# A change to a kernel

A Trainium2 kernel in Tile. Each change is traced through the code before it is run; then its result is given, and at the end why.

## The inputs

From the reference program:

~~~python
D_MODEL = 1024
BATCH = 1
SEQ = 512
DEPTH = 2
HEAD_DIM = 64
ROPE_THETA = 10000.0
NORM_EPS = 1e-6
Q_BLOCK = 128
BIG = 1e9
NSA_HEADS = 8
NSA_KV_GROUPS = 2
NSA_HEADS_PER_GROUP = NSA_HEADS // NSA_KV_GROUPS
CMP_BLOCK = 32
CMP_STRIDE = 16
CMP_HIDDEN = 256
SLC_BLOCK = 64
SLC_TOPK = 16
WINDOW = 512
NSA_WIDTH = NSA_HEADS * HEAD_DIM
NSA_KV_WIDTH = NSA_KV_GROUPS * HEAD_DIM
DIFF_HEADS = 4
DIFF_QK_WIDTH = DIFF_HEADS * 2 * HEAD_DIM
DIFF_V_DIM = 2 * HEAD_DIM
DIFF_WIDTH = DIFF_HEADS * DIFF_V_DIM
SGU_CHUNK = 128
SGU_GROUPS = 4
SGU_WIDTH = 512
SGU_GROUP_DIM = SGU_WIDTH // SGU_GROUPS
N_BRANCHES = 3
BRANCH_WIDTH = 512
D_FF = -(-8 * D_MODEL // (3 * 256)) * 256
IN_SPLITS = [NSA_WIDTH, 6 * NSA_KV_WIDTH, NSA_HEADS * 3,
             DIFF_QK_WIDTH, DIFF_QK_WIDTH, DIFF_WIDTH, 2 * SGU_WIDTH]
D_IN = sum(IN_SPLITS)
IN_OFFSETS = [int(v) for v in np.cumsum(IN_SPLITS)[:-1]]
kernel_name = "hybrid_nsa_diffattn_sgu_block"
~~~

The reference program's inputs, by name, type and shape:

~~~text
x: float32 [1, 512, 1024]
positions: int32 [1, 512]
attn_norm: float32 [2, 1024]
w_in: float32 [2, 1024, 3864]
cmp_pos_k: float32 [2, 32, 64]
cmp_k_w1: float32 [2, 2048, 256]
cmp_k_w2: float32 [2, 256, 64]
cmp_pos_v: float32 [2, 32, 64]
cmp_v_w1: float32 [2, 2048, 256]
cmp_v_w2: float32 [2, 256, 64]
diff_lq1: float32 [2, 64]
diff_lk1: float32 [2, 64]
diff_lq2: float32 [2, 64]
diff_lk2: float32 [2, 64]
diff_subln: float32 [2, 128]
sgu_norm: float32 [2, 512]
sgu_w: float32 [2, 4, 128, 128]
sgu_b: float32 [2, 4, 128]
w_branch_a: float32 [2, 512, 1024]
w_branch_b: float32 [2, 512, 1024]
w_branch_c: float32 [2, 512, 1024]
w_merge: float32 [2, 1024, 3072]
b_merge: float32 [2, 3072]
w_out: float32 [2, 1024, 1024]
ffn_norm: float32 [2, 1024]
w_ffn1: float32 [2, 1024, 2816]
w_ffn3: float32 [2, 1024, 2816]
w_ffn2: float32 [2, 2816, 1024]
final_norm: float32 [1024]
~~~

## The kernel

This version passes the check below. Parts that the changes do not touch are left out, as marked.

~~~python
import math
from contextlib import ExitStack
import numpy as np
import concourse.bass as bass
import concourse.bacc as bacc
import concourse.tile as tile
from concourse import mybir
from concourse.bass_utils import run_bass_kernel_spmd
F32 = mybir.dt.float32
F32R = mybir.dt.float32r
BF16 = mybir.dt.bfloat16
I32 = mybir.dt.int32
AF = mybir.ActivationFunctionType
OP = mybir.AluOpType
PSUM = bass.MemoryType.PSUM
DRAM = bass.MemoryType.DRAM
L, D, S, HD, DFF = 2, 1024, 512, 64, 2816
P, TT, KT, FT = 128, 4, 8, 22
EPS = 1e-6
NEG = -1e30
MAGIC = 12582912.0
QA, KC, VC, KS, VS, KW, VW, GA, QB, KB, VB, UU, VV = (
    0, 512, 640, 768, 896, 1024, 1152, 1280, 1304, 1816, 2328, 2840, 3352)
D_FIN = (10, 17, 31, 34)
D_CMP = (0, 5, 8, 12, 15, 26)
D_ROPE = (2, 11, 16, 19)
D_MX, D_ACT, D_OA, D_XP = (25, 27), (7, 19), (1, 4, 17), 2
D_NORM = (10, 13)
W_NSA, W_DIFF, LAG = 500, 1300, 3
WARM = 12
POOLED = {"g": 512}
(P_AN, P_FN, P_BM, P_SG, P_SUB, P_PK, P_PV, P_FIN) = (0, 8, 16, 40, 44, 45, 61, 77)
NPAR = 85
(C_ID, C_MASK, C_BLK, C_CM, C_VAL, C_TRI, C_FREQ) = (0, 128, 640, 768, 896, 900, 1028)
NCON = 1029
def pair_cols(bases):
    a = np.concatenate([np.arange(b, b + 32) for b in bases])
    return a, a + 32
def chunk_table():
    names = []
    for n in ("KR", "QA0", "QA1", "QB0", "QB1", "KB0", "KB1"):
        names += [(n, "A"), (n, "B")]
    names += [("kc",), ("vc",)] + [("u", m) for m in range(4)]
    t = {n: 1024 for n in names}
    for b in "abc":
        for m in range(8):
            t[("g" + b, m)] = 1024
            t[("b" + b, m)] = 512
    for m in range(8):
        t[("out", m)] = 1024
    for m in range(FT):
        t[("f1", m)] = 1024
        t[("f3", m)] = 1024
    for c in range(22):
        t[("f2", c)] = 1024
    t[("v", 0)] = t[("v", 1)] = 840
    t[("v", 2)] = 560
    for c in range(4):
        t[("vb", c)] = t[("vv", c)] = 1024
        t[("wk", c)] = t[("wv", c)] = 1024
    return {n: (i, w) for i, (n, w) in enumerate(t.items())}
CH = chunk_table()
class Kern:
    def __init__(self, tc, ctx, A):
        self.tc, self.nc, self.A = tc, tc.nc, A
        self.sb = ctx.enter_context(tc.tile_pool(name="sb", bufs=1))
        self.ps = ctx.enter_context(tc.tile_pool(name="ps", bufs=1, space=PSUM))
        self.dr = ctx.enter_context(tc.tile_pool(name="dr", bufs=1, space=DRAM))
        self.pending = []
        self.now = 0
        self.done = set()
        self.order = []
        self.raw, self.split = {}, {}
        self.n_dma = self.n_split = 0
    def t4(self, name, shape, dt=F32):
        return self.sb.tile(shape, dt, name=name, tag="t4", bufs=36)
    def t2(self, name, shape=(P, S), dt=F32):
        return self.sb.tile(list(shape), dt, name=name, tag="t2", bufs=12)
    def small(self, name, n, bufs=4):
        return self.sb.tile([P, n], F32, name=name, tag=name, bufs=bufs)
    def const(self, name, shape, dt=F32, bufs=1):
        return self.sb.tile(list(shape), dt, name=name, tag=name, bufs=bufs)
    def bank(self, tag, shape=(P, S)):
        return self.ps.tile(list(shape), F32, name="ps_" + tag, tag=tag,
                            bufs={"g": 3, "s": 2, "t": 2, "o": 1}[tag])
    def later(self, n, fn, key=None):
        self.pending.append((self.now + n, key, fn))
        self.pending.sort(key=lambda e: e[0])
    def tick(self):
        self.now += 1
        while self.pending and self.pending[0][0] <= self.now:
            self.pending.pop(0)[2]()
    def ensure(self, key=None):
        while any(key is None or p[1] == key for p in self.pending):
            self.pending.pop(0)[2]()
    def index(self, i):
        l, n = self.order[i]
        return l * len(CH) + CH[n][0], CH[n][1]
    def _dma(self, i):
        idx, w = self.index(i)
        t = self.sb.tile([P, 1024], F32, name="wr", tag="wr", bufs=3)
        self.nc.sync.dma_start(t[:, :w], self.A["wst"][idx, :, :w])
        self.raw[i] = (t, w)
    def dma_to(self, i):
        while self.n_dma <= min(i, len(self.order) - 1):
            self._dma(self.n_dma)
            self.n_dma += 1
    def split_to(self, i):
        nc = self.nc
        while self.n_split <= min(i, len(self.order) - 1):
            j = self.n_split
            self.dma_to(j)
            t, w = self.raw.pop(j)
            h = self.sb.tile([P, 1024], F32R, name="wh", tag="wh", bufs=3)
            lo = self.sb.tile([P, 1024], F32R, name="wl", tag="wl", bufs=3)
            cut = w if self.pool_cols == 0 else max(0, w - self.pool_cols)
            nc.scalar.activation(h[:, :w], t[:, :w], AF.Copy)
            for eng, a, b in ((nc.gpsimd, cut, w), (nc.vector, 0, cut)):
                if a < b:
                    eng.tensor_tensor(lo[:, a:b], t[:, a:b], h[:, a:b].bitcast(F32), op=OP.subtract)
            self.split[j] = (h, lo)
            self.n_split += 1
    def chunk(self, i):
        self.split_to(i)
        return self.split[i]
    def ahead(self, i):
        self.dma_to(i + 4)
        self.split_to(i + 2)
    def mm3(self, out, w, x, k, kx, first, last, ts=slice(0, S)):
        nc = self.nc
        (wh, wl), xx = w, x[kx]
        c = slice(k * P, (k + 1) * P)
        nc.tensor.matmul(out, wh[:, c], xx[:, 0, ts], start=first, stop=False)
        nc.tensor.matmul(out, wl[:, c], xx[:, 0, ts], start=False, stop=False)
        nc.tensor.matmul(out, wh[:, c], xx[:, 1, ts], start=False, stop=last)
    def fm(self, i0, evacs, x, K=KT, late=False, hooks=None, tag="g"):
        hooks = hooks or {}
        n = len(evacs)
        outs = [None] * n
        seq = [(m, k) for m in range(n) for k in range(K)]
        if late:
            cuts = late if isinstance(late, tuple) else (K - 1, K)
            seq = [(m, k) for a, b in zip((0,) + cuts, cuts) for m in range(n) for k in range(a, b)]
        for q, (m, k) in enumerate(seq):
            w = self.chunk(i0 + m)
            if outs[m] is None:
                outs[m] = self.bank(tag)
            self.mm3(outs[m], w, x, k, k, k == 0, k == K - 1)
            if (late and ((m == 0 and k == 5) or (m and k == K - 1))) or (not late and k == 3):
                self.ahead(i0 + m)
            if q in hooks:
                hooks[q]()
            if k == K - 1:
                evacs[m](outs[m])
            yield 650
    def tm(self, i0, x, evac, kper, n, cs=None):
        nc = self.nc
        cs = range(-(-KT // kper)) if cs is None else cs
        if cs[0] == 0:
            self.tm_outs = [self.bank(b) for b in "gggo"]
        outs = self.tm_outs
        for c in cs:
            wh, wl = self.chunk(i0 + c - cs[0])
            for t in range(TT):
                ts = slice(t * P, (t + 1) * P)
                o = outs[t][:, :n]
                for k in range(c * kper, min(KT, (c + 1) * kper)):
                    sl = slice((k - c * kper) * n, (k - c * kper + 1) * n)
                    nc.tensor.matmul(o, x[k][:, 0, ts], wh[:, sl], start=(k == 0), stop=False)
                    nc.tensor.matmul(o, x[k][:, 0, ts], wl[:, sl], start=False, stop=False)
                    nc.tensor.matmul(o, x[k][:, 1, ts], wh[:, sl], start=False, stop=(k == KT - 1))
                    yield 650 * n / 512
                if t == 0:
                    self.ahead(i0 + c - cs[0])
                if k == KT - 1:
                    evac(t, outs[t])
    def setup(self):
        nc, A = self.nc, self.A
        self.xT = [self.t4("xT", [P, 2, S]) for _ in range(4)]
        raw = [self.sb.tile([P, 1024], F32, name="wr", tag="wr", bufs=3) for _ in range(2)]
        for j in range(2):
            for k in range(2):
                c = slice(k * S, (k + 1) * S)
                nc.scalar.dma_start(raw[j][:, c], A["wst"][self.index(j)[0], :, c])
        nc.sync.dma_start(self.par[0], A["par"][0])
        for k in range(2):
            nc.sync.dma_start(self.xT[0][:, k, :], A["xT"][0, :, k, :])
        for c in range(1, 4):
            nc.sync.dma_start(self.xT[c], A["xT"][c])
        self.ones = self.const("ones", [P, 2])
        nc.gpsimd.memset(self.ones, 1.0)
        self.mhalf = self.const("mhalf", [P, 4])
        nc.gpsimd.memset(self.mhalf, -0.5)
        nc.scalar.activation(self.ones, self.ones, AF.Identity)
        self.con = self.const("con", [P, NCON])
        warm = self.t2("warm", dt=BF16)
        nc.vector.memset(warm, 0.0)
        wp = self.bank("t")
        for _ in range(WARM):
            nc.tensor.matmul(wp, warm[:, 0:P], warm, start=True, stop=True)
        half = [slice(0, S), slice(S, 2 * S)]
        self.n_dma = 2
# ... lines 203 to 211 left out
        self.xs_d = self.dr.tile([4, P, 2, S], F32, name="xs_d")
        self.first = len(nc.cur_bb.bb.instructions)
        xg = self.xg_new = [self.t4("xg", [P, 2, S], F32R) for _ in range(KT)]
        gcol = lambda k: self.par[0][:, P_AN + k:P_AN + k + 1]
        wh = [self.sb.tile([P, 1024], F32R, name="wh", tag="wh", bufs=3) for _ in range(2)]
        wl = [self.sb.tile([P, 1024], F32R, name="wl", tag="wl", bufs=3) for _ in range(2)]
        def xhi(k):
            nc.scalar.activation(xg[k][:, 0, :], self.xk(k), AF.Identity, scale=gcol(k))
        def xlo(k):
            nc.vector.scalar_tensor_tensor(xg[k][:, 1, :], self.xk(k), gcol(k), xg[k][:, 0, :].bitcast(F32),
                                           op0=OP.mult, op1=OP.subtract)
        def whi(j, s):
            nc.scalar.activation(wh[j][:, s], raw[j][:, s], AF.Copy)
        def wlo(j, s):
            nc.vector.tensor_tensor(wl[j][:, s], raw[j][:, s], wh[j][:, s].bitcast(F32), op=OP.subtract)
# ... lines 227 to 252 left out
    def loads2(self):
        nc, A = self.nc, self.A
        self.pos_t = self.const("pos", [P, P], I32)
        nc.sync.dma_start(self.pos_t, A["pos"])
        nc.sync.dma_start(self.par[1], A["par"][1])
        self.lq = self.t2("lq")
        nc.sync.dma_start(self.lq, bass.AP(tensor=A["lqk"].tensor, offset=A["lqk"].offset,
                                           ap=[[0, P], [1, L * 4 * HD]]))
    def pin(self, first, mark):
        last = {}
        for n, i in enumerate(self.nc.cur_bb.bb.instructions[first:], first):
            if i.engine not in (mybir.EngineType.DVE, mybir.EngineType.Activation, mybir.EngineType.Pool):
                continue
            prev = last.get(i.engine)
            if prev is not None:
                self.tc.add_manual_dep(i, prev.name, mybir.DependencyInfo(
                    mybir.DependencyClass.NoSync, mybir.DependencyReason.DATA), reason="order")
            if n < mark:
                last[i.engine] = i
    def load_x(self, src, c):
        self.xT[c] = self.t4("xT", [P, 2, S])
        self.nc.sync.dma_start(self.xT[c], src[c])
    def xk(self, k):
        return self.xT[k // 2][:, k % 2, :]
    def setup2(self):
# ... lines 278 to 299 left out
        slots = [self.t4("ang", [P, 8, P]) for _ in range(2)]
        used = []
        def sm(name):
            used.append(name)
            return slots[(len(used) - 1) // 8][:, (len(used) - 1) % 8, :]
# ... lines 305 to 318 left out
        yield
        from fractions import Fraction
        pi = Fraction(314159265358979323846264338327950288419716939937510, 10 ** 50)
        c = 1 / (2 * pi)
# ... lines 323 to 332 left out
        def frac(dst, src, mul):
            nc.vector.tensor_scalar(k, src, mul, MAGIC, op0=OP.mult, op1=OP.add)
            nc.vector.tensor_scalar(k, k, MAGIC, None, op0=OP.subtract)
            nc.vector.scalar_tensor_tensor(dst, src, mul, k, op0=OP.mult, op1=OP.subtract)
        first = True
        for j, n in enumerate((2, 2, 1)):
            for i in range(n):
                dst = acc if first else f
                frac(dst, parts[j], cs[i])
                if j == 0 and i == 0:
                    frac(dst, dst, 1.0)
                if not first:
                    nc.vector.tensor_tensor(acc, acc, f, op=OP.add)
                first = False
                yield
        for j, i in ((0, 2), (0, 3), (1, 2), (2, 1), (2, 2)):
# ... lines 349 to 352 left out
        tab_d = self.dr.tile([2, 32, 4, P], F32, name="tab_d")
# ... lines 354 to 371 left out
    def make_xg(self, k, gcol):
        nc = self.nc
        t = self.t4("xg", [P, 2, S], F32R)
        x = self.xk(k)
        nc.scalar.activation(t[:, 0, :], x, AF.Identity, scale=gcol)
        nc.vector.scalar_tensor_tensor(t[:, 1, :], x, gcol, t[:, 0, :].bitcast(F32),
                                       op0=OP.mult, op1=OP.subtract)
        self.square(k)
        self.xg_new[k] = t
    def square(self, k):
        nc = self.nc
        if k == 0:
            self.acc = self.t2("acc")
            nc.scalar.activation(self.acc, self.xk(0), AF.Square)
            return
        sq = self.t2("sq")
        nc.scalar.activation(sq, self.xk(k), AF.Square)
        (nc.vector if k == KT - 1 else nc.gpsimd).tensor_tensor(self.acc, self.acc, sq, op=OP.add)
    def norm_mm(self):
        nc = self.nc
        pt = self.bank("t", [P, 8])
        for t in range(TT):
            nc.tensor.matmul(pt[:, 2 * t:2 * t + 2], self.acc[:, t * P:(t + 1) * P], self.ones,
                             start=True, stop=True)
        self.norm_r(pt[:, 0:8:2])
    def norm_r(self, ss):
        nc = self.nc
        v = self.small("v4", 4, 2)
        self.r4 = self.small("r4", 4, 2)
        self.r4h = self.small("r4h", 4, 2)
        nc.vector.tensor_scalar(v, ss, 1.0 / D, EPS, op0=OP.mult, op1=OP.add)
        nc.gpsimd.tensor_tensor(self.r4, v, self.mhalf, op=OP.pow)
    def norm_bcast(self):
        nc = self.nc
        pt = self.bank("t")
        for t in range(TT):
            nc.tensor.transpose(pt[:, t * P:(t + 1) * P],
                                self.r4[:, t:t + 1].to_broadcast([P, P]), self.ident)
        self.R = self.const("R", [P, S])
        nc.scalar.activation(self.R, pt, AF.Copy)
        nc.gpsimd.tensor_scalar(self.r4h, self.r4, 0.5, None, op0=OP.mult)
    def rot_scale(self):
        nc = self.nc
        self.cosR = self.const("cosR", [P, S])
        self.sinR = self.const("sinR", [P, S])
        nc.gpsimd.tensor_tensor(self.cosR, self.cosT, self.R, op=OP.mult)
        nc.gpsimd.tensor_tensor(self.sinR, self.sinT, self.R, op=OP.mult)
    def gelu_u(self, m):
        def f(ps):
            nc = self.nc
            if m % 2 == 0:
                self.U[m // 2] = self.t4("u", [P, 2, S])
            u = self.U[m // 2][:, m % 2, :]
            nc.vector.tensor_tensor(u, ps, self.R, op=OP.mult)
            nc.scalar.activation(u, u, AF.Gelu_apprx_tanh)
        return f
    def gelu_v(self, t, ps):
        nc = self.nc
        if t % 2 == 0:
            self.V[t] = self.t4("v", [P, 2, S])
            self.V[t], self.V[t + 1] = self.V[t][:, 0, :], self.V[t][:, 1, :]
        v = self.V[t]
        nc.scalar.activation(v, ps, AF.Gelu_apprx_tanh, scale=self.r4[:, t:t + 1])
    def cmp_in(self, which):
        pcol = P_PK if which == "k" else P_PV
        def f(ps):
            nc = self.nc
            xr = self.t4("xr", [P, 2, 264])
            nc.gpsimd.memset(xr[:, :, 256:264], 0.0)
            for g in range(2):
                for lp in range(2):
                    nc.vector.tensor_tensor(xr[64 * lp:64 * lp + 64, g, 0:256],
                                            ps[64 * g:64 * g + 64, lp::2],
                                            self.R[64 * g:64 * g + 64, lp::2], op=OP.mult)
            xp = self.t4("xp", [P, 16, 2, 32])
            pos = self.par[self.l][:, pcol:pcol + 16]
            hi = [self.t4("xh", [P, 8, P], F32R) for _ in range(2)]
            self.X2[which] = hi
            def rest():
                for g in range(2):
                    src = bass.AP(tensor=xr.tensor, offset=xr.offset + g * 264,
                                  ap=[list(xr.ap[0]), [1, 16], [8, 32]])
                    nc.vector.tensor_tensor(xp[:, :, g, :], src,
                                            pos[:, :, None].to_broadcast([P, 16, 32]), op=OP.add)
                for c in range(2):
                    v = xp[:, 8 * c:8 * c + 8].rearrange("p i g n -> p i (g n)")
                    nc.scalar.activation(hi[c][:, :, 0:64], v, AF.Copy)
                    nc.vector.tensor_tensor(hi[c][:, :, 64:128], v, hi[c][:, :, 0:64].bitcast(F32),
                                            op=OP.subtract)
            self.later(D_XP, rest, "X2" + which)
        return f
    def cmp_gemm(self, i0, which, c):
        nc = self.nc
        self.ensure("X2" + which)
        if c == 0:
            self.hid[which] = self.bank("s", [P, 256])
        ps = self.hid[which]
        wh, wl = self.chunk(i0)
        for i in range(4):
            st = self.X2[which][c // 2][:, (c % 2) * 4 + i, :]
            cs = slice(i * 256, (i + 1) * 256)
            nc.tensor.matmul(ps, st, wh[:, cs], start=(c == 0 and i == 0), stop=False)
            nc.tensor.matmul(ps, st, wl[:, cs], start=False, stop=(c == 3 and i == 3))
            if i == 1:
                self.ahead(i0)
# ... lines 477 to 479 left out
        ps = self.hid[which]
# ... lines 481 to 532 left out
    def rope_pair(self, name, raw=None):
        st = {}
        def fa(ps):
            st["A"] = ps
            if raw is not None:
                st["raw"] = self.t4("raw", [P, 2, S])
                self.raw_q[raw] = st["raw"]
                self.nc.scalar.activation(st["raw"][:, 0, :], ps, AF.Copy)
            st["t1"], st["t4"] = self.t2("t1"), self.t2("t4")
            self.nc.vector.tensor_tensor(st["t1"], ps, self.cosR, op=OP.mult)
            self.nc.vector.tensor_tensor(st["t4"], ps, self.sinR, op=OP.mult)
        def fb(ps):
# ... lines 545 to 555 left out
                def hi(p=p, o=o):
                    nc.scalar.activation(p[:, 0, :], o, AF.Copy)
                def lo(p=p, o=o):
                    nc.vector.tensor_tensor(p[:, 1, :], o, p[:, 0, :].bitcast(F32), op=OP.subtract)
                self.later(D_ROPE[0], hi, name)
                self.later(D_ROPE[1], lo, name)
            def out():
                d = self.dr.tile([4, 32, 4, S], F32, name="rp_d", tag="rp_d", bufs=2)
                for j, p in enumerate(pcs):
                    for h in range(4):
                        nc.sync.dma_start(d[j::2, :, h, :].rearrange("a p t -> p a t"),
                                          p[32 * h:32 * h + 32].bitcast(F32))
                st["d"] = d
# ... lines 569 to 589 left out
    def v_evac(self, t, ps):
        nc = self.nc
        r = self.r4[:, t:t + 1]
        src = ps[:, 0:256].rearrange("p (k g d) -> p k g d", k=2, g=2)
        for k in range(2):
            hi = self.V2[k][:, t, :, 0:64]
            nc.scalar.activation(hi, src[:, k], AF.Identity, scale=r)
            nc.vector.scalar_tensor_tensor(self.V2[k][:, t, :, 64:128], src[:, k], r, hi.bitcast(F32),
                                           op0=OP.mult, op1=OP.subtract)
        nc.scalar.activation(self.ga[:, t, :], ps[:, 256:280], AF.Tanh, scale=self.r4h[:, t:t + 1])
        nc.vector.tensor_scalar(self.ga[:, t, :], self.ga[:, t, :], 1.0, 0.5, op0=OP.add, op1=OP.mult)
    def vb_evac(self, t, ps):
        if t % 2 == 0:
            self.Vb[t // 2] = self.t4("vb", [P, 2, S])
        self.nc.scalar.activation(self.Vb[t // 2][:, t % 2, :], ps, AF.Identity, scale=self.r4[:, t:t + 1])
    def sgu_aux(self):
# ... lines 606 to 619 left out
        def norm(t):
            nc.vector.tensor_scalar(self.V[t], self.V[t], rv[:, t:t + 1], None, op0=OP.mult)
        def prod(t):
            ps = self.bank("s", [P, 4, P])
            for g in range(4):
                nc.tensor.matmul(ps[:, g, :], self.V[t][:, g * P:(g + 1) * P], wT[:, g, :],
                                 start=True, stop=True)
            return ps
        def mix(t, ps):
            tmp = self.t2("stmp", (P, 4, P))
            for g in range(4):
                nc.vector.scalar_tensor_tensor(tmp[:, g, :], ps[:, g, :],
                                               self.par[l][:, P_SG + g:P_SG + g + 1], bb[:, g, :],
                                               op0=OP.mult, op1=OP.add)
            for c in range(2):
                nc.gpsimd.tensor_tensor(tmp[:, 2 * c:2 * c + 2, :], tmp[:, 2 * c:2 * c + 2, :],
                                        self.U[c][:, :, t * P:(t + 1) * P], op=OP.mult)
            return tmp
        def split(t, tmp):
            ts = slice(t * P, (t + 1) * P)
            for g in range(4):
                nc.scalar.activation(self.oc[g][:, 0, ts], tmp[:, g, :], AF.Copy)
            for g in range(4):
                nc.vector.tensor_tensor(self.oc[g][:, 1, ts], tmp[:, g, :],
                                        self.oc[g][:, 0, ts].bitcast(F32), op=OP.subtract)
# ... lines 645 to 675 left out
        def s1():
            cm = self.con[:, C_CM:C_CM + P].rearrange("p (t n) -> p t n", t=4)
            for t in range(TT):
                nc.gpsimd.tensor_tensor(st["e"][:, t], st["e"][:, t],
                                        cm[:, t, None, :].to_broadcast([P, 4, 32]), op=OP.add)
        def s2():
            mx = self.small("cmx", 16, 1)
            nc.vector.tensor_reduce(mx, st["e3"], axis=mybir.AxisListType.X, op=OP.max)
            nc.vector.tensor_tensor(st["e3"], st["e3"], mx[:, :, None].to_broadcast([P, 16, 32]),
                                    op=OP.subtract)
            nc.scalar.activation(st["e3"], st["e3"], AF.Exp, scale=0.125)
        def s3():
            sm = self.small("csm", 16, 1)
            nc.vector.tensor_reduce(sm, st["e3"], axis=mybir.AxisListType.X, op=OP.add)
            nc.vector.reciprocal(sm, sm)
            sm3 = sm.rearrange("p (t h) -> p t h", t=4)
            gg = self.ga.rearrange("p t (h b) -> p t h b", b=3)[:, :, 4 * g:4 * g + 4, 0]
            nc.vector.tensor_tensor(sm3, sm3, gg, op=OP.mult)
            val = self.con[:, C_VAL:C_VAL + 4]
            nc.vector.tensor_tensor(sm3, sm3, val[:, :, None].to_broadcast([P, 4, 4]), op=OP.mult)
            nc.vector.tensor_tensor(st["e3"], st["e3"], sm[:, :, None].to_broadcast([P, 16, 32]), op=OP.mult)
        def s4():
            pt = st["pt"] = self.bank("t")
            for t in range(TT):
                nc.tensor.transpose(pt[:, t * P:(t + 1) * P], st["ef"][:, t, :], self.ident)
            pc = self.PcT[g] = self.t4("pcT", [P, 2, S], F32R)
            nc.scalar.activation(pc[:, 0, :], pt, AF.Copy)
        def s5():
            pc = self.PcT[g]
            nc.vector.tensor_tensor(pc[:, 1, :], st["pt"], pc[:, 0, :].bitcast(F32), op=OP.subtract)
        for n, f in zip(D_CMP, (s0, s1, s2, s3, s4, s5)):
            self.later(n, f, "cmp%d" % g)
    def soft(self, s, n, i):
        nc = self.nc
        e = self.t2("e")
        nm, sm = self.small("nm", 1, 8), self.small("sm", 1, 8)
        nc.vector.tensor_tensor_reduce(out=e[:, :n], in0=s[:, :n], in1=self.mask[:, S - n:], scale=-0.125,
                                       scalar=3e38, op0=OP.add, op1=OP.min, accum_out=nm)
        nc.scalar.activation(e[:, :n], e[:, :n], AF.Exp, bias=nm, scale=-1.0, accum_out=sm)
        return e, sm
    def logits(self, q, k, kl, i):
        nc = self.nc
        n = (i + 1) * P
        ts = slice(i * P, (i + 1) * P)
        s = self.bank("s")
        nc.tensor.matmul(s[:, :n], q[:, ts], k[:, :n], start=True, stop=False)
        nc.tensor.matmul(s[:, :n], q[:, ts], kl[:, :n], start=False, stop=True)
        return s
    def nsa(self, g):
        nc = self.nc
        q2 = self.rot["QA%d" % g]
        kh, kl = self.rot["KR"]
        units = [(hh, half, kind, 2 * half + ii) for hh in range(4) for half in range(2)
                 for kind in range(2) for ii in range(2)]
        E, PT, OB, LO = {}, {}, {}, {}
        st = {}
        def sA(u):
            hh, half, kind, i = units[u]
            s = self.logits(q2[hh // 2][:, hh % 2], kh[kind][:, g], kl[kind][:, g], i)
            E[u] = self.soft(s, (i + 1) * P, i)
            return 2 * max(107, (i + 1) * P / 2.4)
        def sN(u):
            hh, half, kind, i = units[u]
            n = (i + 1) * P
            e, sm = E[u]
            h = 4 * g + hh
            gate = self.ga[:, i, 3 * h + 1 + kind:3 * h + 2 + kind]
            nc.vector.reciprocal(sm, sm)
            nc.gpsimd.tensor_scalar(e[:, :n], e[:, :n], sm, gate, op0=OP.mult, op1=OP.mult)
            E[u] = e
        def sB(u):
            hh, half, kind, i = units[u]
            e = E.pop(u)
            ii = i - 2 * half
            nj = 2 * half + 2
            if ii == 0:
                if half == 0:
                    t = self.t4("pt", [P, 2, 2, 256], F32R)
                    PT[hh, half, kind] = (t[:, 0], t[:, 1])
                else:
                    PT[hh, half, kind] = tuple(self.t4("pt", [P, 4, 256], F32R) for _ in range(2))
            hi, lo = (t[:, 0:i + 1, ii * P:(ii + 1) * P] for t in PT[hh, half, kind])
            pt = self.bank("t", [P, 4, P])
            for j in range(i + 1):
                nc.tensor.transpose(pt[:, j, :], e[:, j * P:(j + 1) * P], self.ident)
            nc.scalar.activation(hi, pt[:, 0:i + 1, :], AF.Copy)
            LO[u] = (lo, pt[:, 0:i + 1, :], hi)
            return 109 * (i + 1)
        def sL(u):
            lo, pt, hi = LO.pop(u)
            nc.vector.tensor_tensor(lo, pt, hi.bitcast(F32), op=OP.subtract)
        def sC(u):
            hh, half, kind, i = units[u]
            if i % 2 == 0:
                return 0
            if half == 0 and kind == 0:
                OB[hh] = self.bank("o", [P, 2, 256])
            o = OB[hh][:, half, :]
            cost = 0
            hi, lo = PT.pop((hh, half, kind))
            for j in range(i + 1):
                c0 = P if j == i else 0
                for x, t in enumerate((hi, lo)):
                    nc.tensor.matmul(o[:, c0:], self.V2[kind][:, j, g, :], t[:, j, c0:],
                                     start=(kind == 0 and j == 0 and x == 0), stop=False)
                    cost += 109
            if kind == 1:
                self.ensure("cmp%d" % g)
                for x in range(2):
                    nc.tensor.matmul(o, self.VCS[:, hh, g, :],
                                     self.PcT[g][:, x, half * 256:half * 256 + 256],
                                     start=False, stop=(x == 1))
                cost += 220
            if half == 1 and kind == 1:
                ob = OB.pop(hh).rearrange("p a t -> p (a t)")
                if hh % 2 == 0:
                    st["o"] = self.t2("oa")
                oo = st["o"]
                tmp = self.t2("otmp")
                nc.scalar.activation(tmp[0:64], ob[64:128], AF.Copy)
                def fin():
                    nc.vector.tensor_tensor(oo[64 * (hh % 2):64 * (hh % 2) + 64], ob[0:64], tmp[0:64], op=OP.add)
                self.later(D_OA[0], fin, "oa")
                if hh % 2 == 1:
                    t = self.t4("oa", [P, 2, S], F32R)
                    self.oa[2 * g + hh // 2] = t
                    def hi_():
                        nc.scalar.activation(t[:, 0, :], oo, AF.Copy)
                    def lo_():
                        nc.vector.tensor_tensor(t[:, 1, :], oo, t[:, 0, :].bitcast(F32), op=OP.subtract)
                    self.later(D_OA[1], hi_, "oa")
                    self.later(D_OA[2], lo_, "oa")
            return cost
        n = len(units)
        ok = lambda u: 0 <= u < n
        b = LAG
        for u in range(n + b + 2):
            if ok(u - 1):
                sN(u - 1)
            if ok(u):
                sA(u)
            yield W_NSA
            if ok(u - b - 1):
                sL(u - b - 1)
            if ok(u - b):
                sB(u - b)
            if ok(u - b - 2):
                sC(u - b - 2)
            yield W_NSA
        self.ensure("oa")
    def diff(self, p):
        nc, l = self.nc, self.l
        q2 = self.rot["QB%d" % p]
        kh, kl = self.rot["KB%d" % p]
        units = [(c, i) for c in range(2) for i in range(TT)]
        E, AT, OB = {}, {}, {}
        def sA(u, j):
            c, i = units[u]
            s = self.logits(q2[c][:, j], kh[c][:, j], kl[c][:, j], i)
            E[u, j] = self.soft(s, (i + 1) * P, i)
        def sN(u):
            c, i = units[u]
            n = (i + 1) * P
            (e0, s0), (e1, s1) = E.pop((u, 0)), E.pop((u, 1))
            nc.vector.reciprocal(s0, s0)
            nc.vector.reciprocal(s1, s1)
            nc.vector.tensor_tensor(s1, s1, self.nlam[l], op=OP.mult)
            nc.gpsimd.tensor_scalar(e0[:, :n], e0[:, :n], s0, None, op0=OP.mult)
            E[u] = (e0, e1, s1)
        def sM(u):
            n = (units[u][1] + 1) * P
            e0, e1, s1 = E.pop(u)
            nc.vector.scalar_tensor_tensor(e1[:, :n], e1[:, :n], s1, e0[:, :n], op0=OP.mult, op1=OP.add)
            E[u] = e1
        def sB(u):
            c, i = units[u]
            e = E.pop(u)
            pt = self.bank("t", [P, 4, P])
            for j in range(i + 1):
                nc.tensor.transpose(pt[:, j, :], e[:, j * P:(j + 1) * P], self.ident)
            AT[u] = self.t2("at", (P, 4, P))
            nc.scalar.activation(AT[u][:, 0:i + 1, :], pt[:, 0:i + 1, :], AF.Copy)
        def sC(u):
            c, i = units[u]
            hd = 2 * p + c
            if i == 0:
                OB[c] = self.bank("o", [P, 4, P])
            at = AT.pop(u)
            for j in range(i + 1):
                nc.tensor.matmul(OB[c][:, i, :], at[:, j, :],
                                 self.Vb[j // 2][:, j % 2, hd * P:(hd + 1) * P],
                                 start=(j == 0), stop=(j == i))
            if i == TT - 1:
                fin(c)
        def fin(c):
            hd = 2 * p + c
            o = self.t2("do", (P, 4, P))
            nc.scalar.activation(o, OB.pop(c), AF.Copy)
            st = {}
            def f0():
                ss, rr = self.small("dss", 4, 2), self.small("drr", 4, 2)
                sq = self.t2("dsq", (P, 4, P))
                for i in range(TT):
                    nc.vector.tensor_tensor_reduce(out=sq[:, i, :], in0=o[:, i, :], in1=o[:, i, :], scale=1.0,
                                                   scalar=0.0, op0=OP.mult, op1=OP.add,
                                                   accum_out=ss[:, i:i + 1])
                nc.vector.tensor_scalar(ss, ss, 1.0 / P, EPS, op0=OP.mult, op1=OP.add)
                nc.gpsimd.tensor_tensor(rr, ss, self.mhalf, op=OP.pow)
                st["rr"] = rr
            def f1():
                nc.vector.tensor_tensor(o, o, st["rr"][:, :, None].to_broadcast([P, 4, P]), op=OP.mult)
            def f2():
                pt = st["pt"] = self.bank("t")
                for i in range(TT):
                    nc.tensor.transpose(pt[:, i * P:(i + 1) * P], o[:, i, :], self.ident)
                t = self.ob[hd] = self.t4("ob", [P, 2, S], F32R)
                nc.scalar.activation(t[:, 0, :], pt, AF.Identity, scale=self.sub[l])
            def f3():
                t = self.ob[hd]
                nc.vector.scalar_tensor_tensor(t[:, 1, :], st["pt"], self.sub[l], t[:, 0, :].bitcast(F32),
                                               op0=OP.mult, op1=OP.subtract)
            for n, f in zip(D_FIN, (f0, f1, f2, f3)):
                self.later(n, f, "ob")
        n = len(units)
        ok = lambda u: 0 <= u < n
        for u in range(n + 4):
            if ok(u - 1):
                sN(u - 1)
            if ok(u):
                sA(u, 0)
            yield W_DIFF
            if ok(u):
                sA(u, 1)
            if ok(u - 2):
                sM(u - 2)
            yield W_DIFF
            if ok(u - 3):
                sB(u - 3)
            if ok(u - 4):
                sC(u - 4)
            yield W_DIFF
        if p == 1:
            self.ensure("ob")
    def gate_evac(self, br, m):
        j = "abc".index(br) * 8 + m
        def f(ps):
            nc = self.nc
            t = self.t2("gt")
            nc.vector.tensor_tensor(t, ps, self.R, op=OP.mult)
            nc.scalar.activation(t, t, AF.Tanh, scale=0.5, bias=self.bh[self.l][:, j:j + 1])
            self.gt[br, m] = t
        return f
    def br_evac(self, br, m, first, last):
        def f(ps):
            nc = self.nc
            t = self.gt.pop((br, m))
            if first:
                if m % 2 == 0:
                    self.mix[m // 2] = self.t4("mix", [P, 2, S])
                nc.vector.scalar_tensor_tensor(self.mix[m // 2][:, m % 2, :], t, 1.0, ps, op0=OP.add, op1=OP.mult)
                return
            nc.vector.scalar_tensor_tensor(t, t, 1.0, ps, op0=OP.add, op1=OP.mult)
            mx = self.mix[m // 2][:, m % 2, :]
            nc.gpsimd.tensor_tensor(mx, mx, t, op=OP.add)
            if last:
                x = self.t4("mx", [P, 2, S], F32R)
                self.mx[m] = x
                def hi():
                    nc.scalar.activation(x[:, 0, :], mx, AF.Copy, scale=0.5)
                def lo():
                    nc.vector.scalar_tensor_tensor(x[:, 1, :], mx, 0.5, x[:, 0, :].bitcast(F32),
                                                   op0=OP.mult, op1=OP.subtract)
                self.later(D_MX[0], hi, "mx")
                self.later(D_MX[1], lo, "mx")
        return f
    def merge_tasks(self, add, l, br, first, last, need):
        def gate(i0, m):
            if last and m == 0:
                for c in range(4):
                    self.load_x(self.xsrc, c)
            yield from self.fm(i0, [self.gate_evac(br, m)], self.xg)
        def branch(i0, m):
            x = {"a": self.oa, "b": self.ob, "c": self.oc}[br]
            yield from self.fm(i0, [self.br_evac(br, m, first, last)], x, K=4)
            if m == 7 and last:
                self.ensure("mx")
        B = br.upper()
        for m in range(9):
            if m < 8:
                add("g%s%d" % (B, m), [("g" + br, m)], lambda i0, m=m: gate(i0, m))
            if m:
                add("b%s%d" % (B, m - 1), [("b" + br, m - 1)], lambda i0, m=m: branch(i0, m - 1), need=need)
    def x_evac(self, k, gcol):
        def f(ps):
            x = self.xk(k)
            self.nc.vector.tensor_tensor(x, x, ps, op=OP.add)
            if gcol is None:
                self.fin_x(k)
            else:
                self.make_xg(k, gcol(k))
        return f
    def ffn_a(self, m):
        def f(ps):
            t = self.t2("fa")
            self.nc.vector.tensor_tensor(t, ps, self.R, op=OP.mult)
            self.nc.scalar.activation(t, t, AF.Silu)
            self.fa[m] = t
        return f
    def ffn_b(self, m):
        def f(ps):
            nc = self.nc
            t = self.t2("fb")
            nc.vector.tensor_tensor(t, ps, self.R, op=OP.mult)
            nc.vector.tensor_tensor(t, t, self.fa.pop(m), op=OP.mult)
            x = self.t4("act", [P, 2, S], F32R)
            self.act[m] = x
            def hi():
                nc.scalar.activation(x[:, 0, :], t, AF.Copy)
            def lo():
                nc.vector.tensor_tensor(x[:, 1, :], t, x[:, 0, :].bitcast(F32), op=OP.subtract)
            self.later(D_ACT[0], hi, "act")
            self.later(D_ACT[1], lo, "act")
        return f
    def ffn2(self, i0, m, evac):
        if m == 0:
            self.ensure("act")
        ps = self.bank("g")
        for k in range(FT):
            b = m * FT + k
            c, pos = divmod(b, 8)
            w = self.chunk(i0 + c)
            if pos == 2:
                self.ahead(i0 + c)
            self.mm3(ps, w, self.act, pos, k, k == 0, k == FT - 1)
            if k == FT - 1:
                evac(ps)
            yield 650
    def fin_x(self, k, ts=slice(0, S)):
        nc = self.nc
        x = self.xk(k)[:, ts]
        if k == 0:
            self.acc = sq = self.t2("acc")
        elif k == KT - 1:
            sq = self.sq7
        else:
            sq = self.t2("sq")
        nc.scalar.activation(sq[:, ts], x, AF.Square)
        if 0 < k < KT - 1:
            (nc.vector if k == KT - 2 else nc.gpsimd).tensor_tensor(self.acc[:, ts], self.acc[:, ts], sq[:, ts],
                                                                   op=OP.add)
        nc.scalar.activation(x, x, AF.Identity, scale=self.par[0][:, P_FIN + k:P_FIN + k + 1])
    def fin_evac(self, k, ts):
        def f(ps):
            x = self.xk(k)[:, ts]
            self.nc.vector.tensor_tensor(x, x, ps, op=OP.add)
            self.fin_x(k, ts)
        return f
    def ffn2_tail(self, i0):
        self.sq7 = self.t2("sq7")
        m = KT - 1
        for half in range(2):
            ts = slice(256 * half, 256 * half + 256)
            ps = self.bank("g")[:, :256]
            for k in range(FT):
                c, pos = divmod(m * FT + k, 8)
                w = self.chunk(i0 + c)
                if pos == 2 and half == 0:
                    self.ahead(i0 + c)
                self.mm3(ps, w, self.act, pos, k, k == 0, k == FT - 1, ts)
                if k == FT - 1:
                    self.fin_evac(m, ts)(ps)
                if half == 1 and k == 4:
                    self.fin_norm(0)
                if half == 1 and k == 11:
                    self.fin_scale(0)
                yield 325
        self.fin_norm(1)
        self.fin_scale(1)
    def fin_norm(self, half):
        nc = self.nc
        pt = self.bank("t", [P, 4])
        for t in range(2):
            c = slice((2 * half + t) * P, (2 * half + t + 1) * P)
            for i, a in enumerate((self.acc, self.sq7)):
                nc.tensor.matmul(pt[:, 2 * t:2 * t + 2], a[:, c], self.ones, start=(i == 0), stop=(i == 1))
        v, r = self.small("v2", 2, 2), self.small("r2", 2, 2)
        nc.vector.tensor_scalar(v, pt[:, 0:4:2], 1.0 / D, EPS, op0=OP.mult, op1=OP.add)
        nc.gpsimd.tensor_tensor(r, v, self.mhalf[:, 0:2], op=OP.pow)
        self.r2 = r
    def fin_scale(self, half):
        nc = self.nc
        ts = slice(256 * half, 256 * half + 256)
# ... lines 1068 to 1072 left out
        R = self.R[:, ts]
        nc.scalar.activation(R, pt, AF.Copy)
        for k in range(KT):
            x = self.xk(k)[:, ts]
            (nc.gpsimd if k in (2, 5) else nc.vector).tensor_tensor(x, x, R, op=OP.mult)
            if k % 2:
                nc.sync.dma_start(self.A["out"][k - 1:k + 1, :, ts].rearrange("k p t -> p k t"),
                                  self.xT[k // 2][:, :, ts])
    def spill_x(self):
        for c in range(4):
            self.nc.sync.dma_start(self.xs_d[c], self.xT[c])
    def layer_tasks(self, l):
        par = self.par[l]
        an = lambda k: par[:, P_AN + k:P_AN + k + 1]
        fn = lambda k: par[:, P_FN + k:P_FN + k + 1]
        an2 = (lambda k: self.par[l + 1][:, P_AN + k:P_AN + k + 1]) if l + 1 < L else None
        T = []
        def start():
            self.l = l
            self.xg = self.xg_new
            self.U, self.V, self.X2, self.hid = [None] * 2, [None] * 4, {}, {}
            self.raw_q, self.rot, self.PcT = {}, {}, {}
            self.V2 = [None] * 2
            self.Vb = [None] * 2
            self.oa, self.ob, self.mix, self.mx, self.gt = [None] * 4, [None] * 4, [None] * 4, [None] * 8, {}
            if l == 0:
                self.xsrc = self.A["xT"]
            else:
                self.spill_x()
                self.xsrc = self.xs_d
        def loads():
            if l == 0:
                self.loads2()
            sw = self.t4("sw", [P, 2, 4, P])
            self.swT, self.sbb = sw[:, 0], sw[:, 1]
            self.w2 = self.t4("w2", [P, 640])
            self.nc.sync.dma_start(self.swT, self.A["swT"][l])
            sb = self.A["sgb"][l]
            self.nc.sync.dma_start(self.sbb, bass.AP(tensor=sb.tensor, offset=sb.offset,
                                                     ap=[[0, P], [P, 4], [1, P]]))
            self.nc.sync.dma_start(self.w2, self.A["cw2"][l])
        def add(name, chunks, fn_, need=(), ratio=0.0):
            T.append((name, [(l, c) for c in chunks], fn_, need, ratio))
        def g_first(i0):
            start()
            ev = [self.cmp_in("k"), self.cmp_in("v")]
            if l:
                yield from self.fm(i0, ev, self.xg, late=True, hooks={D_NORM[0]: self.norm_mm, D_NORM[1]: self.norm_bcast})
                return
            yield from self.fm(i0, [lambda ps, f=f, n=n: self.later(n, lambda: f(ps), "ev") for n, f in zip((1000, 1001), ev)],
                               self.xg, late=(2, 4, 6, 8))
        def g_rope(name, raw=None):
            def f(i0):
                yield from self.fm(i0, self.rope_pair(name, raw), self.xg)
            return f
        def g_v(i0):
            self.V2 = [self.t4("v2", [P, 4, 2, P], F32R) for _ in range(2)]
            self.ga = self.const("ga", [P, 4, 24])
            yield from self.tm(i0, self.xg, self.v_evac, 3, 280)
        def g_kr(i0):
            self.ensure("tables")
            self.rot_scale()
            yield from self.fm(i0, self.rope_pair("KR"), self.xg)
        def g_u(m):
            hooks = {}
            if l == m == 0:
                hooks = {5: self.norm_bcast, 6: lambda: self.ensure("ev")}
            elif m == 1:
                hooks = {1: loads}
            add("u%d" % m, [("u", m)], lambda i0: self.fm(i0, [self.gelu_u(m)], self.xg, hooks=hooks,
                                                          tag="s" if l == 0 and m == 1 else "g"))
        def g_w(x, c):
            add("w%s%d" % (x, c), [("w" + x, c)], lambda i0: self.cmp_gemm(i0, x, c))
        def g_vv(c):
            add("vv" if c == 3 else "vvp%d" % c, [("vv", c)],
                lambda i0: self.tm(i0, self.xg, self.gelu_v, 2, 512, range(c, c + 1)))
        add("kvc", [("kc",), ("vc",)], g_first)
        for m in range(3):
            g_u(m)
        g_w("k", 0)
        g_u(3)
        g_w("k", 1)
        g_vv(0)
        g_w("k", 2)
        g_vv(1)
        g_w("k", 3)
        g_vv(2)
        g_vv(3)
        g_w("v", 0)
        add("V", [("v", c) for c in range(3)], g_v)
        g_w("v", 1)
        add("KR", [("KR", "A"), ("KR", "B")], g_kr, need=["tables"])
        g_w("v", 2)
        g_w("v", 3)
        add("QA0", [("QA0", "A"), ("QA0", "B")], g_rope("QA0", 0))
        add("QA1", [("QA1", "A"), ("QA1", "B")], g_rope("QA1", 1))
        self.merge_tasks(add, l, "c", True, False, ["sgu"])
        add("vb", [("vb", c) for c in range(4)], lambda i0: self.tm(i0, self.xg, self.vb_evac, 2, 512))
        add("KB0", [("KB0", "A"), ("KB0", "B")], g_rope("KB0"), need=["nsa1"])
        add("QB0", [("QB0", "A"), ("QB0", "B")], g_rope("QB0"))
        add("KB1", [("KB1", "A"), ("KB1", "B")], g_rope("KB1"))
        add("QB1", [("QB1", "A"), ("QB1", "B")], g_rope("QB1"))
        self.merge_tasks(add, l, "a", False, False, ["nsa1"])
        self.merge_tasks(add, l, "b", False, True, ["diff1"])
        def g_out(i0):
            self.xg_new = [None] * KT
            yield from self.fm(i0, [self.x_evac(0, fn), self.x_evac(1, fn)], self.mx, late=True)
        add("out01", [("out", 0), ("out", 1)], g_out)
        for m in range(2, 8):
            add("out%d" % m, [("out", m)], lambda i0, m=m: self.fm(i0, [self.x_evac(m, fn)], self.mx))
        def g_f0(i0):
            self.xg = self.xg_new
            self.act, self.fa = [None] * FT, {}
            yield from self.fm(i0, [self.ffn_a(0), self.ffn_b(0)], self.xg, late=True,
                               hooks={D_NORM[0]: self.norm_mm, D_NORM[1]: self.norm_bcast})
        add("f0", [("f1", 0), ("f3", 0)], g_f0)
        for m in range(1, FT):
            add("f%d" % m, [("f1", m), ("f3", m)],
                lambda i0, m=m: self.fm(i0, [self.ffn_a(m), self.ffn_b(m)], self.xg))
        def g_f2(i0):
            self.xg_new = [None] * KT
            last = l == L - 1
            for m in range(KT - 1 if last else KT):
                yield from self.ffn2(i0, m, self.x_evac(m, an2))
            if last:
                yield from self.ffn2_tail(i0)
        add("f2", [("f2", c) for c in range(22)], g_f2)
        return T
    def aux_tasks(self, l):
        X = []
        if l == 0:
            def tables():
                for _ in self.setup2():
                    yield 1300
            X.append(("tables", ["u10"], tables))
        X.append(("cmpk", ["wk3%d" % l], lambda: self.cmp_aux("k")))
        X.append(("sgu", ["vv%d" % l], self.sgu_aux))
        X.append(("cmpv", ["wv3%d" % l], lambda: self.cmp_aux("v")))
        Y = []
        def nsa(g):
            if g == 0:
                yield 7000
            self.ensure("QA%d" % g)
            self.cmp_soft(g)
            yield from self.nsa(g)
        def diff(p):
            if p == 0:
                yield 7000
            self.ensure("QB%d" % p)
            yield from self.diff(p)
        Y.append(("nsa0", ["V%d" % l, "QA0%d" % l, "cmpv%d" % l], lambda: nsa(0)))
        Y.append(("nsa1", ["QA1%d" % l], lambda: nsa(1)))
        Y.append(("diff0", ["vb%d" % l, "QB0%d" % l], lambda: diff(0)))
        Y.append(("diff1", ["QB1%d" % l], lambda: diff(1)))
        return X, Y
    def run(self):
        self.pool_cols = 0
        self.par = [self.const(f"par{l}", [P, NPAR]) for l in range(L)]
        tasks = []
        lanes = [[], []]
        tag = lambda n, l: n if n == "tables" else n + str(l)
        for l in range(L):
            for n, chunks, f, need, ratio in self.layer_tasks(l):
                tasks.append((n + str(l), chunks, f, [tag(x, l) for x in need]))
            for lane, X in zip(lanes, self.aux_tasks(l)):
                lane += [(tag(n, l), need, f) for n, need, f in X]
        for t in tasks:
            self.order += t[1]
        self.setup()
        cur = [[0, None, 0.0] for _ in lanes]
        def step(j):
            c = cur[j]
            if c[1] is None:
                if c[0] >= len(lanes[j]):
                    return None
                n, need, f = lanes[j][c[0]]
                if any(x not in self.done for x in need):
                    return None
                c[1] = f()
            try:
                w = next(c[1])
                self.tick()
                return w
            except StopIteration:
                self.done.add(lanes[j][c[0]][0])
                c[0] += 1
                c[1] = None
                return 0
        i0 = 0
        for n, chunks, f, need in tasks:
            self.pool_cols = POOLED.get(n[0], 0)
            for x in need:
                while x not in self.done:
                    if [step(j) for j in range(len(lanes))] == [None] * len(lanes):
                        raise RuntimeError("blocked: %s needs %s" % (n, x))
            for c in f(i0):
                self.tick()
                for j in range(len(lanes)):
                    cur[j][2] += c
                    while cur[j][2] > 0:
                        w = step(j)
                        if w is None:
                            cur[j][2] = 0.0
                            break
# ... lines 1277 to 1279 left out
            if n == "u20":
                self.pin(self.first, self.mark)
        self.ensure()
def pack(inp):
    f = lambda n: np.asarray(inp[n])
    w_in = f("w_in")
    wst = np.zeros((L * len(CH), P, 1024), np.float32)
    def put(l, name, w):
        k = w.shape[0] // P
        i, n = CH[name]
        wst[l * len(CH) + i, :, :n] = w.reshape(k, P, -1).transpose(1, 0, 2).reshape(P, n)
# ... lines 1291 to 1328 left out
    cw2 = np.zeros((L, P, 640), np.float32)
    col = lambda v: v.reshape(-1, P).T
    for l in range(L):
        par[l, :, P_AN:P_AN + 8] = col(f("attn_norm")[l])
# ... lines 1333 to 1354 left out
    con[:, C_FREQ] = np.tile(freq, 4)
# ... lines 1356 to 1365 left out
def kernel(**inputs):
    nc = bacc.Bacc("TRN2", target_bir_lowering=False, num_devices=1, dynamic_dma_scratch_size=1024)
    arrays, A = {}, {}
    for n, a in pack(inputs).items():
        a = np.ascontiguousarray(a)
        arrays["in_" + n] = a
        A[n] = nc.dram_tensor("in_" + n, a.shape, mybir.dt.from_np(a.dtype), kind="ExternalInput").ap()
    A["out"] = nc.dram_tensor("out_y", (KT, P, S), F32, kind="ExternalOutput").ap()
# ... lines 1374 to 1379 left out
~~~

## The check

Each version is built for the chip and then run in the instruction-level simulator with its race detector on. The run must end, and the outputs must be finite and agree with the reference within bounds. A version can fail by a data race, a semaphore race, a deadlock, NaN or inf, wrong values, a read of memory that it has not written, or a refusal by the build. The simulator fills memory that was never written with NaN and refuses most reads of bytes that still belong to an earlier tile. Tile gives a tile its slot at its first write; tiles of one tag take their slots in the order in which the code first writes them, while other ready work may be reordered; a deadlock over slots is found when the kernel is built.

## Change 1, to the kernel above

~~~diff
--- before.py
+++ after.py
@@ -93,6 +93,9 @@
     def ensure(self, key=None):
         while any(key is None or p[1] == key for p in self.pending):
             self.pending.pop(0)[2]()
+    def settle(self, key, w):
+        while any(p[1] == key for p in self.pending):
+            yield w
     def index(self, i):
         l, n = self.order[i]
         return l * len(CH) + CH[n][0], CH[n][1]
@@ -822,7 +825,7 @@
             if ok(u - b - 2):
                 sC(u - b - 2)
             yield W_NSA
-        self.ensure("oa")
+        yield from self.settle("oa", W_NSA)
     def diff(self, p):
         nc, l = self.nc, self.l
         q2 = self.rot["QB%d" % p]
@@ -915,7 +918,7 @@
                 sC(u - 4)
             yield W_DIFF
         if p == 1:
-            self.ensure("ob")
+            yield from self.settle("ob", 600)
     def gate_evac(self, br, m):
         j = "abc".index(br) * 8 + m
         def f(ps):
@@ -948,7 +951,7 @@
                 self.later(D_MX[0], hi, "mx")
                 self.later(D_MX[1], lo, "mx")
         return f
-    def merge_tasks(self, add, l, br, first, last, need):
+    def merge_tasks(self, add, l, br, first, last, need, lead=1):
         def gate(i0, m):
             if last and m == 0:
                 for c in range(4):
@@ -960,11 +963,11 @@
             if m == 7 and last:
                 self.ensure("mx")
         B = br.upper()
-        for m in range(9):
+        for m in range(8 + lead):
             if m < 8:
                 add("g%s%d" % (B, m), [("g" + br, m)], lambda i0, m=m: gate(i0, m))
-            if m:
-                add("b%s%d" % (B, m - 1), [("b" + br, m - 1)], lambda i0, m=m: branch(i0, m - 1), need=need)
+            if m >= lead:
+                add("b%s%d" % (B, m - lead), [("b" + br, m - lead)], lambda i0, m=m: branch(i0, m - lead), need=need)
     def x_evac(self, k, gcol):
         def f(ps):
             x = self.xk(k)
@@ -1173,7 +1176,7 @@
         add("KB1", [("KB1", "A"), ("KB1", "B")], g_rope("KB1"))
         add("QB1", [("QB1", "A"), ("QB1", "B")], g_rope("QB1"))
         self.merge_tasks(add, l, "a", False, False, ["nsa1"])
-        self.merge_tasks(add, l, "b", False, True, ["diff1"])
+        self.merge_tasks(add, l, "b", False, True, ["diff1"], lead=2)
         def g_out(i0):
             self.xg_new = [None] * KT
             yield from self.fm(i0, [self.x_evac(0, fn), self.x_evac(1, fn)], self.mx, late=True)
~~~

### Trace

1. The hunks in order.
 - New generator `settle(key, w)`: yields while a keyed entry is pending. It touches no tile.
 - The end of `nsa` changes `ensure("oa")` to `settle("oa", 500)`. This touches the timing of `oo`, `otmp` (t2), `oa` (t4, 36 slots) and bank "o" (1 slot).
 - The end of `diff` (p == 1) changes `ensure("ob")` to `settle("ob", 600)`: `ob` tiles (t4), `do`/`dsq` (t2), bank "t".
 - `merge_tasks` gets `lead`: the range becomes `8 + lead`, the branch index `m - lead`. It touches chunk order and the `gt` tiles (t2, 12 slots).
 - Branch "b" passes `lead=2`.

2. Can `settle` spin for ever while the kernel is traced? `step` does `w = next(c[1])`, then `self.tick()`. Each tick raises `now` and pops due entries. The longest "oa" delay is 17 and the longest "ob" delay is 34. The blocked test needs every lane to return None, and a settling lane returns 500 or 600. The Python side ends.

3. Are the lead indices right? For lead=2, m runs 0..9: gB0, gB1, gB2, bB0, ..., gB7, bB5, bB6 (m=8), bB7 (m=9). `branch(i0, m - lead)` receives 0..7, the same number as its chunk `("b"+br, m-lead)`. `if m == 7 and last: self.ensure("mx")` tests the inner m and fires in bB7. `self.order` is built from the same task list, so weights and consumers agree. With lead=1 the sequence equals the old one.

4. Does a third `gt` exhaust t2? Before bB0, `gt[b,0..2]` are live, so 9 slots remain for `diff`. At `sA(u,1)` about two `e` each for u, u-1 and u-2, one for u-3, one `at` and one `do` or `dsq` are held in code order. That is 9 to 10 beside 3 `gt`, possibly 13. However, `sN` and `sM` of written units need no new t2 tile and free every `e0`, and `sC` frees `at` with only bank "o". Those are ready instructions that may be taken ahead, so this excess alone gives no cycle. For t4, gB7 now precedes bB5, so `xg` ends while fewer `mx` tiles exist.

5. What else did the removed `ensure("oa")` fix? It closed nsa0 at once, so nsa1 began immediately. Now nsa0 ends after `self.later(D_OA[2], lo_, "oa")`, 17 ticks after the last `sC`. Per 500 of lane cost there is one lane tick plus 500/650 = 0.77 main ticks, so 1.77 ticks. 17/1.77 is about 9 yields, about 4500 cost. nsa1 is shifted by that amount against the main task list. The question is who shares a resource with it there.

6. Bank "o" has one slot: `"o": 1`. Its users there are `OB[hh]` in `nsa`, and `self.bank(b) for b in "gggo"` in `tm`, run by `vb`. Position of nsa1 when `vb` starts: lane 1 opens at the end of QA0 (with cmpv done). The main list then charges QA1 2·8·650 = 10400, eight gates 8·8·650 = 41600 and eight branches 8·4·650 = 20800, in total 72800. The lane needs 7000 + 37·1000 for nsa0 and 37·1000 for nsa1, in total 81000. Before the change 8200 is left at the start of `vb`; after it about 12700.

7. `vb` timeline: `tm` with kper=2 yields 650 per (t, k). `outs[3]`, the "o" tile, is first written at the seventh group, cost 6·650 = 3900. Its last matmul and evac come with c=3, t=3, near 20800. `Vb[0]` (t4) is first written at c=3, t=0, about 25·650 = 16300, and `Vb[1]` at t=2, about 18900.

8. nsa1 timeline: `OB[3]` is allocated in `sC` for unit 25 (hh=3, half 0, kind 0, i=1). That is loop u=30 after its first yield, with 6500 of lane cost left.
 - Before: 8200 - 6500 = 1700, earlier than 3900. The "o" order is OB[3], then vb. `vb` waits for OB[3], whose remaining matmuls need nothing from `vb`.
 - After: 12700 - 6500 = 6200, later than 3900. The order becomes OB[2] (last matmul near 4200), vb, OB[3].

9. Does vb-before-OB[3] matter? OB[3]'s first write waits for release of `outs[3]`, which needs `vb_evac(3, ps)`: `activation(self.Vb[1][:, 1, :], ps, ...)`. That needs `Vb[1]`, a t4 tile. Where does nsa1's last `oa` tile stand in t4 order? hh=3 finishes at `sC` for unit 31 (u=36), cost about 12200. `hi_` follows four ticks later, about 13300: `nc.scalar.activation(t[:, 0, :], oo, AF.Copy)`, the first write of a `t4("oa")` tile. That precedes 16300 and 18900, so `oa[3]` comes before both `Vb` tiles.

10. The chain, link by link. `Vb[1]`'s first write comes after the first write of `oa[3]` (same tag, code order). That write reads `oo`, written by `fin` from `ob[0:64]` and `tmp`, both out of OB[3]. OB[3] needs the single "o" slot, held by vb's `outs[3]`. That slot is freed only after the evac into `Vb[1]`. The cycle closes regardless of how many t4 slots are free. Reordering other ready work does not cut it, since every link is a data dependence, the one-slot bank or the order within a tag.

11. How much depends on unseen lines? Lane 1's start needs `cmpv`, whose bodies are partly left out (`sgu_aux`, `cmp_aux`). A late start by δ moves both figures to 1700+δ and 6200+δ. The old order stays safe only for δ below 2200, and the new one stays inside the window 3900 to roughly 11000. An early start is impossible, since QA0 is needed. A forced advance through need "sgu" is unlikely, since `cmpv` follows `sgu` on lane 0. The margin of about 2300 exceeds the error in the settle estimate (one or two yields).

12. Remaining place: `settle("ob", 600)` ends before bB0 through need "diff1", and the `f3` entries are popped before the lane is done. bB0 therefore reads written `ob` tiles. No new operand or dtype appears.

13. Weighing: index changes, `gt` pressure and the "ob" drain close. The shift of nsa1 against `vb` puts vb's "o" bank ahead of OB[3] while `oa[3]` stays ahead of `Vb` in t4. It depends on a cost count rather than a race, and it would be met when the kernel is built. The forecast is a slot deadlock.

Verdict before the run: it deadlocks (chance of passing: 22 in 100).

### Result

The version deadlocked.

~~~text
DeadlockException: Deadlock detected!
Tile ps_o_3115 (needed by I-3116, InstMatmult from kernel.py::782) is waiting for a slot of tag 'o' of pool 'ps' (bufs=1); all of that tag's slots are held by ps_o_2928.
Tile ps_g_3274 (needed by I-3275, InstMatmult from kernel.py::136) is waiting for a slot of tag 'g' of pool 'ps' (bufs=3); all of that tag's slots are held by ps_g_2925, ps_g_2926, ps_g_2927.
Tile wh_3324 (needed by I-3326, InstActivation from kernel.py::120) is waiting for a slot of tag 'wh' (without tag= or offset=, a tile's tag is its name) of pool 'sb' (bufs=3); all of that tag's slots are held by wh_3199, wh_3245, wh_3289.
Tile wr_3363 (needed by I-3364, InstDMACopy from kernel.py::105) is waiting for a slot of tag 'wr' (without tag= or offset=, a tile's tag is its name) of pool 'sb' (bufs=3); all of that tag's slots are held by wr_3243, wr_3287, wr_3322.
If the tiles on a line above must be live at the same time, raise bufs= for their tag or give some of them another tag.
  line 1377, in kernel: with tile.TileContext(nc) as tc, ExitStack() as ctx:
~~~

## Trying a fix

Steps 8 to 10 found it: ps_o_2928, allocated with ps_g_2925 to ps_g_2927, is vb's outs[3]; ps_o_3115, wanted at kernel.py::782 in sC, is by their count OB[3] of nsa1. A repair can keep vb's "o" bank out of nsa1; vb alone can wait.

~~~diff
--- before.py
+++ after.py
@@ -1171,5 +1171,5 @@
         add("QA1", [("QA1", "A"), ("QA1", "B")], g_rope("QA1", 1))
         self.merge_tasks(add, l, "c", True, False, ["sgu"])
-        add("vb", [("vb", c) for c in range(4)], lambda i0: self.tm(i0, self.xg, self.vb_evac, 2, 512))
+        add("vb", [("vb", c) for c in range(4)], lambda i0: self.tm(i0, self.xg, self.vb_evac, 2, 512), need=["nsa1"])
         add("KB0", [("KB0", "A"), ("KB0", "B")], g_rope("KB0"), need=["nsa1"])
         add("QB0", [("QB0", "A"), ("QB0", "B")], g_rope("QB0"))
~~~

All of nsa1, its settle included, is now written before vb takes bank "o", whatever the lane cost, and diff0 already needs vb. oa[3] still precedes both Vb tiles in t4, and nsa1 does not read Vb, so no wait leads backwards. The remaining risk is a fault hidden behind this one: three gt tiles leave diff nine t2 slots; its ready steps should free enough. The weight is towards a pass. Chance of passing: 85 in 100.

The patched version passed the check.

The pass confirms that keeping `vb`'s "o" bank behind nsa1 cures the fault, for either layer and without the cost count; it was not run on a chip. It does not show that `ps_o_3115` is `OB[3]` rather than another `OB` tile of nsa1; that rests on the count. The patch keeps the lines of the change but gives up writing `vb` between nsa1's last units. It orders more than the fault asks, and by the count of step 6 the settle of nsa1 now runs while the main list waits, so no main work is written during it. "vb alone can wait" is too narrow: `nsa` could also settle only when g is 1, which by the count restores the old order in bank "o"; that was not run and would still rest on the cost count.

## Why change 1 failed

The rule comes from the stated slot rules and the code: tag "o" has one slot, and first writes within a tag keep code order. A holder of that slot must therefore be able to finish without anything the waiter produces. Before the change nothing declared this for `vb`; `self.ensure("oa")` at the end of `nsa` merely started nsa1 early enough that `OB[3]` came first. The message names no t4 tile, so that link rests on the code.

On a chip. The build stops while the instructions are being ordered, so no program exists and nothing reaches a chip.

The trace in hindsight. The forecast of a deadlock was right. Steps 5 to 10 decided it: the delay of nsa1, the one-slot "o" bank, then `oa[3]` ahead of `Vb` in t4. Step 7 is false twice: "about 25·650 = 16300" should be 26·650 = 16900, because `evac` runs after the second yield of its group, and "about 18900" should be 30·650 = 19500. Both corrections widen the gap in favour of the cycle. Step 10 names only `Vb[1]`; that `ps_g_2925` is still held suggests that `Vb[0]` was stuck too. Steps 6 and 11 rest on lane 1's start, which depends on partly omitted bodies; the result fits them. The pass of the patched version bears out steps 4 and 12 for that version, for it keeps `lead=2` and both settles.

To carry over. When a change alters when a generator in an interleaved lane ends, recount against the main task list the code order of first writes in every tag whose slots can all be held, the one-slot tags first, and check whether the new holder's evacuation needs a tile of another tag queued behind the waiter's result. Where it does, state the order as a need of the task and do not leave it to a cost count.
